# A change to a kernel

A Trainium2 kernel in Tile. Each change is traced through the code before it is run; then its result is given, and at the end why.

## The inputs

From the reference program:

~~~python
D_MODEL = 1024
BATCH = 1
SEQ = 2048
DEPTH = 2
DEC_BATCH = 8
DEC_SEQ = 4
PAST_LEN = 4096
PAGE_SIZE = 128
N_A_LAYERS = DEPTH // 2
N_B_LAYERS = DEPTH - N_A_LAYERS
EXPAND = 2
BRANCH_WIDTH = EXPAND * D_MODEL
A_HEADS = 4
A_KEY_WIDTH = D_MODEL // 2
A_HEAD_DK = A_KEY_WIDTH // A_HEADS
A_HEAD_DV = BRANCH_WIDTH // A_HEADS
A_GATE_RANK = 16
A_GATE_NORMALIZER = 16.0
A_CHUNK = 64
A_IN_WIDTH = 2 * A_KEY_WIDTH + 2 * BRANCH_WIDTH + A_GATE_RANK
B_HEAD_DIM = 64
B_HEADS = BRANCH_WIDTH // B_HEAD_DIM
B_KV_HEADS = 4
B_GROUP = B_HEADS // B_KV_HEADS
B_KV_WIDTH = B_KV_HEADS * B_HEAD_DIM
B_IN_WIDTH = 2 * BRANCH_WIDTH
WINDOW = 128
SWA_BLOCK = 128
ROPE_THETA = 10000.0
RMS_EPS = 1e-6
kernel_name = 'yoco_gla_swa_sink_decoder_step'
_drawn_inputs = setup_inputs
def setup_inputs(seed: int = 0) -> dict:
    key = jax.random.key(seed)
    ks = jax.random.split(key, 24)
    def nrm(k, shape, scale):
        return jax.random.normal(k, shape, jnp.float32) * scale
    win_buf = min(WINDOW, PAST_LEN)
    return {
        'x_prompt': nrm(ks[0], (BATCH, SEQ, D_MODEL), 1.0),
        'x_sample': nrm(ks[1], (DEC_BATCH, DEC_SEQ, D_MODEL), 1.0),
        'state_gla': nrm(ks[2], (N_A_LAYERS, DEC_BATCH, A_HEADS, A_HEAD_DK, A_HEAD_DV), 0.5),
        'cache_swa_k': nrm(ks[3], (DEC_BATCH, win_buf, B_KV_HEADS, B_HEAD_DIM), 1.0),
        'cache_swa_v': nrm(ks[4], (DEC_BATCH, win_buf, B_KV_HEADS, B_HEAD_DIM), 1.0),
        'a_norm': 1.0 + nrm(ks[5], (N_A_LAYERS, D_MODEL), 0.02),
        'a_w_in': nrm(ks[6], (N_A_LAYERS, D_MODEL, A_IN_WIDTH), D_MODEL ** -0.5),
        'a_w_gate2': nrm(ks[7], (N_A_LAYERS, A_GATE_RANK, A_KEY_WIDTH), A_GATE_RANK ** -0.5),
        'a_b_gate': nrm(ks[8], (N_A_LAYERS, A_KEY_WIDTH), 0.1),
        'a_out_norm': 1.0 + nrm(ks[9], (N_A_LAYERS, A_HEAD_DV), 0.02),
        'a_w_out': nrm(ks[10], (N_A_LAYERS, BRANCH_WIDTH, D_MODEL), BRANCH_WIDTH ** -0.5),
        'kv_norm': 1.0 + nrm(ks[11], (D_MODEL,), 0.02),
        'w_k': nrm(ks[12], (D_MODEL, B_KV_WIDTH), D_MODEL ** -0.5),
        'w_v': nrm(ks[13], (D_MODEL, B_KV_WIDTH), D_MODEL ** -0.5),
        'k_norm': 1.0 + nrm(ks[14], (B_HEAD_DIM,), 0.02),
        'b_norm': 1.0 + nrm(ks[15], (N_B_LAYERS, D_MODEL), 0.02),
        'b_w_in': nrm(ks[16], (N_B_LAYERS, D_MODEL, B_IN_WIDTH), D_MODEL ** -0.5),
        'b_q_norm': 1.0 + nrm(ks[17], (N_B_LAYERS, B_HEAD_DIM), 0.02),
        'b_sinks': nrm(ks[18], (N_B_LAYERS, B_HEADS), 0.5),
        'b_w_out': nrm(ks[19], (N_B_LAYERS, BRANCH_WIDTH, D_MODEL), BRANCH_WIDTH ** -0.5),
    }
def setup_inputs(seed=0):
    import zlib
    import numpy as np
    out = dict(_drawn_inputs(seed))
    spreads = {}
    factors = {'a_out_norm': 5.524,
     'kv_norm': 2.755,
     'k_norm': 2.936,
     'b_norm': 8.0,
     'b_q_norm': 8.0,
     'b_sinks': 58.857}
    for name, (base, spread) in spreads.items():
        noise = np.random.default_rng([zlib.crc32(name.encode()), seed]).standard_normal(out[name].shape)
        drawn = base * np.exp(spread * noise) if base else spread * noise
        out[name] = __import__('jax').numpy.asarray(drawn.astype(out[name].dtype))
    for name, factor in factors.items():
        out[name] = (out[name] * factor).astype(out[name].dtype)
    return out
~~~

## The kernel

This version passes the check below. Parts that the changes do not touch are left out, as marked.

~~~python
from contextlib import ExitStack
import numpy as np
import concourse.bass as bass
import concourse.tile as tile
from concourse import mybir
from concourse.masks import make_identity
F32 = mybir.dt.float32
F16 = mybir.dt.float16
BF16 = mybir.dt.bfloat16
U8 = mybir.dt.uint8
AF = mybir.ActivationFunctionType
ALU = mybir.AluOpType
# ... lines 13 to 15 left out
P = 128
D = 1024
SEQ = 2048
NCH = SEQ // P
NBL = 4
KT = D // P
AH, DK, DV = 4, 128, 512
RANK = 16
HD = 64
NKV = 4
GRP = 8
NS, TS = 8, 4
SMP = NS * TS
WIN = 128
PAST = 4096
# ... lines 31 to 33 left out
SU = 1024.0
SW = 1024.0
DESC = 1.0 / (SU * SW)
SQ = 64.0
# ... lines 38 to 52 left out
PR = (1, 4, 2, 0)
# ... lines 54 to 64 left out
def _body(tc, nc, cp, sb, ps, dr, i, o):
# ... lines 66 to 69 left out
    def T(tag, shape, dt, bufs=None):
        return sb.tile(shape, dt, tag=tag, name=nm(tag), **({} if bufs is None else {"bufs": bufs}))
    def PT(tag, shape, dt=F32, bufs=1):
        return ps.tile(shape, dt, tag=tag, name=nm(tag), bufs=bufs)
    def C(tag, shape, dt):
        return cp.tile(shape, dt, tag=tag, name=tag)
# ... lines 76 to 81 left out
    def mm(*a, **k):
        return order(nc.tensor.matmul(*a, **k))
    def tp(*a):
        return order(nc.tensor.transpose(*a))
    def later(dst, src, q=None):
        tc.keep_in_program_order((q or nc.sync).dma_start(dst, src))
# ... lines 88 to 101 left out
    idh = C("idh", [P, P], F16)
# ... lines 103 to 109 left out
    def gain(t, src, load):
        load(t, src.rearrange("(k p) -> p k", p=P))
        dve.tensor_scalar(t, t, SW, None, ALU.mult)
    gs_a, gs_kv, gs_b = (C(n, [P, KT], F32) for n in ("gsa", "gskv", "gsb"))
    gs_o = C("gso", [P, 4], F32)
# ... lines 115 to 123 left out
    def weave(main, fill):
        main, fill = list(main), list(fill)
        done = 0
        for n, f in enumerate(main):
            f()
            upto = len(fill) * (n + 1) // len(main)
            for g in fill[done:upto]:
                g()
            done = upto
        for g in fill[done:]:
            g()
    def run(steps):
        for f in steps:
            f()
    def mix(a, b):
        out = []
        weave([lambda f=f: out.append(f) for f in a], [lambda f=f: out.append(f) for f in b])
# ... lines 141 to 152 left out
    def split(dst, src, sc=None, eng=dve, put=lambda x: x):
# ... lines 154 to 164 left out
    class Unit:
# ... lines 166 to 172 left out
        def raw(self, half, raw=None):
# ... lines 174 to 176 left out
            for n, (off, w, src) in enumerate(self.parts):
# ... lines 178 to 182 left out
                sync.dma_start(
                    raw.rearrange("p (k c) -> p k c", c=ncol)[:, :, off : off + w],
                    src[half * nk * P : (half + 1) * nk * P].rearrange("(k p) c -> p k c", p=P),
                )
            return raw
        def convert(self, half, raw, dst, put=lambda x: x):
            ncol, gs = self.ncol, self.gs
            nk = 512 // ncol
            if gs is None:
                split((dst(0), dst(1)), raw, SW, put=put)
                return
            for n in range(nk):
                d = slice(n * ncol, (n + 1) * ncol)
                k = self.kts[half * nk + n]
                split((dst(0)[:, d], dst(1)[:, d]), raw[:, d], gs[:, k : k + 1], put=put)
        def load(self, half, raw=None):
            if self.t is None:
                self.t = T("W", [P, 2, 1024], F16, NW)
            self.convert(half, self.raw(half) if raw is None else raw, lambda hl: self.t[:, hl, half * 512 : half * 512 + 512])
        def prepare(self):
            uniq[0] += 1
            self.pre = dr.tile([P, 2, 1024], F16, tag=f"pre{uniq[0]}", name=f"pre{uniq[0]}")
            def one(half):
                raw = self.raw(half)
                flush()
                def rest():
                    t = T("pst", [P, 2, 512], F16, 2)
                    self.convert(half, raw, lambda hl: t[:, hl], tc.keep_in_program_order)
# ... lines 211 to 216 left out
        def __call__(self, k, hl, s):
            return self.t.rearrange("p z (k c) -> p z k c", c=self.ncol)[:, hl, k, s]
    ALL = slice(0, None)
    class Cols:
        def __init__(self, w, c0, ncol, gs, ng):
            self.per = 1024 // ncol
            self.units = []
            for u in range(w.shape[0] // P // self.per):
# ... lines 225 to 230 left out
        def __call__(self, kt, hl, s=ALL):
            return self.units[kt // self.per](kt % self.per, hl, s)
        def cols(self, n):
            return [lambda kt, hl, x=x: self(kt, hl, slice(x * P, (x + 1) * P)) for x in range(n)]
    PASSES = ((0, 0), (0, 1), (1, 0))
    def proj_steps(out, lhs, rhs, nk, per=4):
        todo = [(k, n, a, b) for k in range(nk) for n, (a, b) in enumerate(PASSES)]
        box = []
        def step(part):
            if not box:
                box.append(out())
            for k, n, a, b in part:
                mm(box[0], lhs(k, a), rhs(k, b), start=k == 0 and n == 0, stop=k == nk - 1 and n == 2)
        return [lambda part=todo[x : x + per]: step(part) for x in range(0, len(todo), per)], box
    def norm_T(xh, n, dst, flat=False):
# ... lines 246 to 251 left out
        xt = [T("ogT", [P, D], F16, 2) for _ in range(2)]
        for half in range(2):
            cs = slice(half * 512, half * 512 + 512)
            split((xt[0][:n, cs], xt[1][:n, cs]), xh[half], r[:n, 0:1])
        for hl in range(2):
            if flat:
                sync.dma_start(dst(hl), xt[hl][:n])
            else:
                sync.dma_start(dst(hl), xt[hl][:n], transpose=True)
    room = T("uT", [P, 8, 512], F32, 4)
    uT = [T("uT", [P, KT, 2, 512], F16, 4) for _ in range(NBL - 1)] + [None]
    uTs = C("uTs", [P, KT, 2, SMP], F16)
    wg_raw = T("E", [P, KT, RANK], F32, 2)
    nc.scalar.dma_start(wg_raw, i["a_w_in"][0, :, 5120:5136].rearrange("(k p) c -> p k c", p=P))
    wg = T("ogTs", [P, KT, 6 * RANK], F16, 1)
    w2 = T("w2", [6 * RANK, 512], F16, 1)
    gl = T("gl", [6 * RANK, NBL, 512], F16, 1)
    gls = C("gls", [6 * RANK, SMP], F16)
    def split_wg():
        pool.tensor_tensor(wg_raw, wg_raw, gs_a.unsqueeze(2).to_broadcast([P, KT, RANK]), ALU.mult)
# ... lines 272 to 275 left out
    w2_raw = T("pst", [6 * RANK, 512], F32, 2)
    def load_w2(n):
        pool.dma_start(w2_raw[n * RANK : (n + 1) * RANK], i["a_w_gate2"][0])
    def split_w2():
        raw = w2_raw
        act(w2, raw, AF.Copy, scale=SW)
        lo = slice(2 * RANK, 4 * RANK)
        dve.scalar_tensor_tensor(w2[lo], raw[lo], SW, w2[lo], ALU.mult, ALU.subtract)
    def glow_mm(pg, u, s):
        for k in range(KT):
            for b in range(2):
                mm(pg[: 6 * RANK, s], wg[:, k, :], u[:, k, b, s], start=k == 0 and b == 0, stop=k == KT - 1 and b == 1)
    def glow(u, n, dst, pg=None):
        if pg is None:
            pg = PT("tr", [P, 512], bufs=2)
            glow_mm(pg, u, slice(0, n))
        act(dst, pg[: 6 * RANK, :n], AF.Copy, scale=DESC * SQ)
        lo = slice(4 * RANK, 6 * RANK)
        dve.scalar_tensor_tensor(dst[lo], pg[lo, :n], DESC * SQ, dst[lo], ALU.mult, ALU.subtract)
    def logs(g, h, n, bt, between=None):
        pz = PT("tr", [P, 512], bufs=2)
        mm(pz[:, :n], w2[:, h * P : (h + 1) * P], g, start=True, stop=True)
        t = T("E", [P, 512], F32, 2)
        sc = 1.0 / (SQ * SW)
# ... lines 300 to 308 left out
    def decays(g, h, between=None):
        d1, dt = T("bt", [P, 512], F32, 2), T("bt", [P, 512], F32, 2)
        logs(g, h, 512, d1, between)
        out, at = {1: d1}, [0]
        def pair(m):
            k = 512 // m
            two = out[m // 2].rearrange("p (b z) -> p b z", z=2)
            out[m] = dt[:, at[0] : at[0] + k]
            pool.tensor_tensor(out[m], two[:, :, 0], two[:, :, 1], ALU.mult)
            at[0] += k
# ... lines 319 to 321 left out
        run(steps)
        return out
    class Norm:
        def __init__(self, c, x, tags, side):
            self.c, self.x, self.tags, self.side = c, x, tags, side
# ... lines 327 to 332 left out
            for half in range(2):
                sync.dma_start(self.xh[half], i["x_prompt"][0, self.c * P : (self.c + 1) * P, half * 512 : half * 512 + 512])
        def square(self):
            ss = T("ss", [P, 3], F32, 4)
            act(T("og", [P, 512], BF16, 1), self.xh[0], AF.Square, accum_out=ss[:, 0:1])
            if self.side:
                act(T("og", [P, 512], BF16, 1), self.xh[1], AF.Square, accum_out=ss[:, 1:2])
            else:
                dve.tensor_tensor_reduce(T("S", [P, 512], F32, 1), self.xh[1], self.xh[1], 1.0, 0.0, ALU.mult, ALU.add, ss[:, 1:2])
            dve.tensor_tensor(ss[:, 2:3], ss[:, 0:1], ss[:, 1:2], ALU.add)
            self.r = rsqrt(ss[:, 2:3], P, 1.0 / D / SU / SU, EPS / SU / SU)
        def split(self):
            self.xt = [T(tag, [P, D], F16, 2) for tag in self.tags]
# ... lines 346 to 351 stand in the diff
                sync.dma_start(uT[c // 4][:, :, hl, c % 4 * P : c % 4 * P + P], self.xt[hl], transpose=True)
    def u_steps(j):
        def chunk(c):
            if uT[j] is None:
                uT[j] = T("uT", [P, KT, 2, 512], F16, 4)
            t = T("W", [P, D], F32, NW)
            xh = [t[:, :512], t[:, 512:]]
            for half in range(2):
                sync.dma_start(xh[half], i["x_prompt"][0, j * 512 + c * P : j * 512 + (c + 1) * P, half * 512 : half * 512 + 512])
            norm_T(xh, P, lambda hl: uT[j][:, :, hl, c * P : (c + 1) * P])
        return behind([lambda c=c: chunk(c) for c in range(4)], 20)
    def glow_u(j):
        glow(uT[j], 512, gl[:, j])
    xs_in = i["x_sample"].flatten_outer_dims()
    def us_step():
# ... lines 367 to 369 left out
        norm_T(xh, SMP, lambda hl: uTs[:, :, hl, :])
# ... lines 371 to 373 left out
    def head_weights(h):
# ... lines 375 to 379 left out
        w.q = lambda kt, hl: w.qk[kt // 4](kt % 4, hl, slice(0, P))
        w.k = lambda kt, hl: w.qk[kt // 4](kt % 4, hl, slice(P, 2 * P))
        w.v = Cols(w_in, 1024 + h * DV, 512, gs_a, KT)
        w.g = Cols(w_in, 3072 + h * DV, 512, gs_a, KT)
        return w
    class Blk:
# ... lines 386 to 388 left out
        def qk_steps(self):
            out = []
            for w, at in ((self.w.q, 1), (self.w.k, 0)):
                st, box = proj_steps(lambda: PT("pj", [P, 512], bufs=2), w, lambda k, b: uT[self.j][:, k, b, :], KT)
                def fin(at=at, box=box):
                    if at:
                        self.kq = T("KQ", [P, 2, 512], F32, 1)
                    act(self.kq[:, at], box[0], AF.Copy, scale=DESC * SQ)
                out += st + [fin]
            def lg():
                self.dec = decays(gl[:, self.j], self.h)
            if self.h == 0:
                out.insert(2, lambda: glow_u(self.j))
            return out[:4] + [lg] + out[4:]
        def qk_first(self):
            pt = [PT("pj", [P, 512], bufs=2) for _ in range(2)]
# ... lines 405 to 420 stand in the diff
            def dec():
                self.dec, steps = decays(gl[:, 0], self.h, first)
                return steps
            return low, chunk, fin, dec
        def vg_steps(self, c, which_=(0, 1)):
            out = []
            for which in which_:
                w = (self.w.v, self.w.g)[which]
                st, box = proj_steps(lambda: PT("pj", [P, 512], bufs=2), lambda k, a: uT[self.j][:, k, a, c * P : (c + 1) * P], w, KT)
                def fin(which=which, box=box):
                    if which == 0:
                        v = T("v", [P, 2, 512], F16, 4)
                        split((v[:, 0], v[:, 1]), box[0], DESC * SQ)
                        self.v[c] = v
                    else:
                        s = T("sg", [P, 512], F32, 4)
                        act(s, box[0], AF.Silu, scale=DESC)
# ... lines 438 to 440 left out
        def product(self, tag="E"):
            E = self.E = T(tag, [P, 512], F32, 2)
            dve.tensor_tensor(E, self.kq[:, 1], self.kq[:, 0], ALU.mult)
        def level_steps(self, early=False):
            box = {}
            def diag_2():
# ... lines 447 to 449 left out
                pd = PT("lev", [P, 512])
                for c in range(4):
                    for a in range(2):
                        mm(pd[:, c : c + 1], X[:, a, c * P : (c + 1) * P], one_h, start=a == 0, stop=a == 1)
                dve.tensor_tensor(Sv, idf.unsqueeze(1).to_broadcast([P, 4, P]), pd[:, :4].unsqueeze(2).to_broadcast([P, 4, P]), ALU.mult)
            def diag_1():
                X = box["X"] = T("X", [P, 2, 512], F16, 2)
                if early:
                    dve.tensor_tensor(self.kq[:, 1], self.kq[:, 1], self.dec[1], ALU.mult)
                    split((X[:, 0], X[:, 1]), self.E, SST / (SQ * SQ))
            def diag():
                self.product()
                diag_1()
                split((box["X"][:, 0], box["X"][:, 1]), self.E, SST / (SQ * SQ))
                diag_2()
                dve.tensor_tensor(self.kq[:, 1], self.kq[:, 1], self.dec[1], ALU.mult)
# ... lines 466 to 468 left out
            def level_1(li, m):
                kq = self.kq
                NB = 256 // m
                halves = kq.rearrange("p a (B z m) -> p a B z m", z=2, m=m)
# ... lines 473 to 481 left out
            def level_2(li, m):
                S, X = self.S, box.pop(m)
                pl = PT("lev", [P, 512])
                for c in range(4):
                    for n, (a, b) in enumerate(PASSES):
                        mm(
# ... lines 488 to 498 left out
            ls = list(reversed(list(enumerate(LEVELS))))
# ... lines 500 to 503 left out
        def decay_steps(self):
            def qe_():
# ... lines 506 to 508 left out
                split((qe[:, 0], qe[:, 1]), self.kq[:, 1])
            def ke_():
                kx = T("X", [P, 2, 512], F16, 2)
                split((kx[:, 0], kx[:, 1]), self.kq[:, 0])
                ke = self.ke = T("ke", [P, 2, 512], F16, NG)
                sync.dma_start(ke.rearrange("p a (c d) -> p (a c) d", d=P), kx.rearrange("p a x -> p (a x)"), transpose=True)
            def sh_():
                Sh = self.Sh = T("Sh", [P, 2, 512], F16, NG)
                split((Sh[:, 0], Sh[:, 1]), self.S, SST / (SQ * SQ))
            return behind([qe_, ke_, sh_], 300)
        def chunk_steps(self, c):
            s = slice(c * P, (c + 1) * P)
# ... lines 521 to 524 left out
            def kv():
                v = self.v[c]
                pkv = PT("kv", [P, 512])
                for n, (a, b) in enumerate(PASSES):
                    mm(pkv, self.ke[:, a, s], v[:, b], start=n == 0, stop=n == 2)
# ... lines 530 to 536 left out
            def out():
                v = self.v[c]
                po = box["po"] = PT("o", [P, 512], bufs=2)
                for n, (a, b) in enumerate(PASSES):
                    mm(po, self.Sh[:, a, s], v[:, b], start=n == 0, stop=first and n == 2)
                if not first:
                    sh = box["old"][1]
                    for n, (a, b) in enumerate(PASSES):
                        mm(po, self.qe[:, a, s], sh[:, b], start=False, stop=n == 2)
            def upd():
                sn = box["sn"]
                if last:
                    fin = T("E", [P, 512], F32, 2)
                    act(fin, sn, AF.Copy, scale=1.0 / (SQ * SQ))
                    sync.dma_start(o["st_p"][0, 0, h], fin)
                else:
                    snh = T("sth", [P, 2, 512], F16, 2)
                    split((snh[:, 0], snh[:, 1]), sn, SST / (SQ * SQ))
# ... lines 555 to 577 left out
    def sproj_steps(tiles, nk, act_hi_lo, kts=None, bank=("pj", 2)):
# ... lines 579 to 593 left out
        def total(dst, x0, x1, scale):
            for a in range(x0, x1, 1):
                if a == x0 or a % 8 == 0:
                    b = min(x1, a // 8 * 8 + 8)
                    src = box[a // 8][:, a % 8 : b - a // 8 * 8]
# ... lines 599 to 607 left out
    class SampleA:
# ... lines 609 to 622 left out
        def steps(self):
# ... lines 624 to 673 left out
            def stack():
# ... lines 675 to 690 left out
                po = bx["po"] = PT("o", [P, 512], bufs=2)[:, : 8 * SMP].rearrange("p (x z t) -> p x z t", z=2, t=SMP)
                for x in range(4):
                    mm(po[:, x, 0], vst[:, x * P : (x + 1) * P], bx["Sh"], start=x == 0, stop=False, skip_group_check=True)
            def seq(b):
# ... lines 695 to 702 left out
                sh = T("pst", [P, 2, 512], F16, 2)
                split((sh[:, 0], sh[:, 1]), sr, SST)
                ts = slice(b * TS, (b + 1) * TS)
                for x in range(4):
                    vs = slice(x * P, (x + 1) * P)
                    mm(bx["po"][:, x, :, ts], sh[:, 0, vs], bx["qe"][:, :, ts], start=False, stop=False, skip_group_check=True)
                    mm(bx["po"][:, x, 0, ts], sh[:, 1, vs], bx["qe"][:, 0, ts], start=False, stop=b == NS - 1 and x == 3, skip_group_check=True)
                km = T("skn", [96, P], F16, 2)
                dve.tensor_scalar(km, bx["kst"], bm[:, b : b + 1], None, ALU.mult)
                pkv = PT("kv", [P, 512])
                mm(pkv, km, bx["vst"], start=True, stop=True)
                act(sr, sr, AF.Copy, scale=bx["d"][4][:, b : b + 1])
                dve.scalar_tensor_tensor(sr, pkv, 1.0 / (SQ * SQ), sr, ALU.mult, ALU.add)
# ... lines 716 to 719 left out
            def fin():
                po = bx["po"]
                ob = T("pst", [P, 2, 4, SMP], F32, 2)
                ot, sq = ob[:, 0], ob[:, 1]
                act(ot, po[:, :, 1], AF.Copy)
                dve.tensor_tensor(ot, po[:, :, 0], ot, ALU.add)
                act(sq, ot, AF.Square)
                pq = PT("tr", [SMP, 1], bufs=2)
                for x in range(4):
                    mm(pq, sq[:, x], onef[:, 0:1], start=x == 0, stop=x == 3)
# ... lines 730 to 735 left out
                pr = PT("tr", [P, SMP], bufs=2)
                mm(pr, onef[:SMP], dg, start=True, stop=True)
# ... lines 738 to 741 left out
            return [diag, lambda: level(1, 1), lambda: level(0, 2), mid, stack] + [lambda b=b: seq(b) for b in range(NS)] + [fin]
    def out_w(w, half, gs):
        return Cols(w, half * 512, 512, gs, 4)
    class KV(Cols):
        def __init__(self):
            self.per = 2
            kv = NKV * HD
            rows = [slice(u * 2 * P, (u + 1) * 2 * P) for u in range(KT // 2)]
            self.units = [Unit([(0, kv, i["w_k"][x]), (kv, kv, i["w_v"][x])], 2 * kv, gs_kv, [2 * u, 2 * u + 1], NKV) for u, x in enumerate(rows)]
    kvw = KV()
    class GroupW:
        def __init__(self, g):
            self.kv = [kvw] if g == 0 else []
            self.q = Cols(i["b_w_in"][0], g * 512, 512, gs_b, KT)
            self.g = Cols(i["b_w_in"][0], BW + g * 512, 512, gs_b, KT)
# ... lines 757 to 760 left out
    gw = [GroupW(g) for g in range(NKV)]
    tags = ["pst"]
    UP = [4 * (m // 2) + m % 2 for m in range(8)]
    def form_steps(m):
        b, f = {}, {}
        def load():
            two = T("KQ", [P, 2, 512], F32, 1)
            for n, (r, z) in enumerate(((0, 0), (0, 1), (1, 0), (1, 1))):
# ... lines 769 to 773 left out
        def put(n):
            def sub(x, y):
                t = T("sth", [P, 512], F32, 2)
                pool.tensor_tensor(t, x, y, ALU.subtract)
                f[n] = t
            if n == 2:
                sub(b[0, 1], b[0, 0])
            elif n == 1:
                sub(b[1, 1], f[2])
            elif n == 4:
                sub(b[1, 1], b[0, 1])
            elif n == 6:
                sub(b[1, 0], f[1])
            t = T(tags[0], [P, 2, 512], F16, 2)
            tags.append(tags.pop(0))
            split((t[:, 0], t[:, 1]), f[n], SWB)
            pool.dma_start(wfd[n][:, m], t)
        return behind([load] + [lambda n=n: put(n) for n in (0, 2, 1, 3, 6, 5, 4)], 200)
    prep = [f for w in gw for f in w.prepare()] + behind([flush], 200) + [f for m in range(8) for f in form_steps(m)]
    def some(n=2):
        out = prep[:n]
        del prep[:n]
        return out
    def rope_table(n, w, hf):
        H2 = HD // 2
        N2 = NCH // 2
        t = T("pst", [P, N2, HD], F32, 2)
        sync.dma_start(t, i["c_rope"][w, :, hf * N2 : (hf + 1) * N2])
        g = gq[:, n, :].unsqueeze(1)
        if w == 0:
            pool.tensor_tensor(t, t, g.to_broadcast([P, N2, HD]), ALU.mult)
        else:
            pool.tensor_tensor(t[:, :, :H2], t[:, :, :H2], g[:, :, H2:].to_broadcast([P, N2, H2]), ALU.mult)
            pool.tensor_tensor(t[:, :, H2:], t[:, :, H2:], g[:, :, :H2].to_broadcast([P, N2, H2]), ALU.mult)
# ... lines 808 to 811 left out
    qk_low, qk_chunk, qk_gl, qk_dec = cur.qk_first()
    bgate = C("bgate", [P, 2 * AH], F32)
    lvm = T("lvm", [P, 7, 256], U8, 1)
    lvf = T("pst", [P, 7, 64], F32, 2)
# ... lines 816 to 821 left out
    us = [
        Norm(c, x, tags, False)
        for c, (x, tags) in enumerate(((("st", "sth"), ("ogT", "ogT")), (("st", "sth"), ("ke", "ke")), (("v", "v"), ("qe", "qe")), (("v", "v"), ("Sh", "Sh"))))
    ]
    us += [Norm(4 + c, x, tags, True) for c, (x, tags) in enumerate(((None, ("ogT", "ogT")), (None, ("sth", "sth")), (("sg", "sg"), ("ogT", "ogT")), (("sg", "sg"), ("sth", "sth"))))]
    units = [(u, half) for w in (hw[0].qk, hw[0].v.units, hw[0].g.units) for u in w for half in range(2)]
    raws, free = [], [room[:, x] for x in range(8)]
    def fetch(n=1):
        for _ in range(n):
# ... lines 831 to 833 left out
    def ready(n=1):
        for _ in range(n):
            u, half = units[made[0]]
            u.load(half, raws[made[0]])
            if made[0] < 8:
                free.append(raws[made[0]])
            made[0] += 1
    pin[0] = True
    us[0].load()
    fetch()
    us[1].load()
    fetch(2)
    us[2].load()
    fetch()
    us[3].load()
    fetch(7)
    us[0].square()
# ... lines 851 to 876 stand in the diff
    split_w2()
    dve.tensor_scalar(bgate[:, AH:], bgate[:, :AH], SQ * SW, None, ALU.mult)
    us[4].load()
    us[5].load()
    qk_low(3)
# ... lines 882 to 888 stand in the diff
    one, two = cur.level_steps(True)
    dec_ = cur.decay_steps()
    chain = [[one[0], dec[0], one[1], dec[1]]]
    for n in range(2, 8):
        chain.append([two[n - 2], one[n]] + dec[n : n + 1] + [ready] + [x.square for x in us[n + 2 : n + 3] if n < 6])
    chain.append([two[6], dec_[0], ready, two[7], dec_[1], dec_[2]] + [f for x in us[4:] for f in (x.split, x.turn)])
    main = [f for c in range(4) for f in cur.vg_steps(c, (0,))] + cur.vg_steps(0, (1,))
    gone = 0
    for n, fs in enumerate(chain):
        upto = 7 + 3 * n if n else 4
        run(main[gone:upto])
        gone = upto
        run(fs)
    run(main[gone:])
    pin[0] = False
    fixed[0] = False
    wo, wo1 = (out_w(i["a_w_out"][0], half, gs_o) for half in range(2))
    box_o = {}
    def wo_aside():
        box_o["first"] = T("uT", [P, 4, 8, P], F16, 4)
# ... lines 909 to 914 stand in the diff
    sparts = []
    for n, (h, j) in enumerate(blocks):
        nxt = None
        if n + 1 < len(blocks):
            h2, j2 = blocks[n + 1]
            nxt = Blk(h2, j2, hw[h2])
        side = []
        if n == 0:
            side = u_steps(2)
        elif n == 1:
            side = u_steps(3) + [us_step]
        lv = nxt.level_steps() if nxt else []
        last = j == NBL - 1
        late = j == 0 and h > 0
        if n > 0:
            weave(cur.vg_steps(0, (0,) if late else (0, 1)), prev_tail)
# ... lines 931 to 934 left out
        if nxt and n > 0:
            run(nxt.qk_steps())
        if late:
            weave(cur.vg_steps(0, (1,)), [])
        if last:
            ch = [cur.chunk_steps(c) for c in range(3)]
            weave([f for c in range(1, 4) for f in cur.vg_steps(c, (0,))], ch[0] + lv[:3] + ch[1][:3] + lv[3:5] + ch[2][:3])
            run(hw[h + 1].v.steps() if h + 1 < AH else wo.steps()[4:])
            for c in range(1, 4):
                weave(cur.vg_steps(c, (1,)), (ch[c - 1][3:] if c > 1 else []) + lv[3 + c * 2 : 5 + c * 2])
            for f in ch[2][3:]:
                f()
            run(hw[h + 1].g.steps() if h + 1 < AH else wo1.steps()[8:])
        else:
            for c in range(3):
                if n == len(blocks) - 2:
                    if c == 0:
# ... lines 952 to 1015 stand in the diff
            prev_tail += sparts[:4]
            del sparts[:4]
            if nxt is None:
                prev_tail += sparts
        cur = nxt
    def a_out(c):
        ot, hs = [], []
        def load():
            for q in range(4):
                ot.append(box_o["first"][:, q] if c == 0 else T(("sg", "v")[c % 2], [P, 8, P], F16, 4))
                sync.dma_start(ot[q], ogd[c][:, q % 2, q // 2 * 8 : q // 2 * 8 + 8])
        def fin(half, pp):
            cs = slice(half * 512, half * 512 + 512)
# ... lines 1029 to 1037 left out
            if c >= NCH - 4:
                norm_T(hs, P, lambda hl: ud[cc][:, hl], flat=True)
                return
            if cc == 0:
                uT[c // 4] = T("uT", [P, KT, 2, 512], F16, 4)
            u = uT[c // 4]
            norm_T(hs, P, lambda hl: u[:, :, hl, cc * P : (cc + 1) * P])
        out = []
        for half, w in enumerate((wo, wo1)):
            st, box = proj_steps(lambda half=half: PT(("pj", "o")[half], [P, 512], bufs=2), lambda k, a: ot[k // 8 * 2 + a][:, k % 8, :], w, 16)
            out.append(st + [lambda half=half, box=box: fin(half, box[0])])
        return load, out
    def out_sample(tiles, half, finish_s, kts=None, sc=OSC):
        st, total = sproj_steps(tiles, len(kts or range(16)), lambda: ogTs[0], kts, (("lev", "kv")[half], 1))
        def fin():
            t = T(("ssg", "sqk")[half], [P, 4, SMP], F32, 1)
            total(t, 0, 4, sc)
            pt = PT("tr", [SMP, 512], bufs=2)
            for x in range(4):
                tp(pt[:, x * P : (x + 1) * P], t[:, x, :], idf)
            finish_s(half, pt)
        return st + [fin]
    def a_finish_s(half, pt):
        cs = slice(half * 512, half * 512 + 512)
# ... lines 1062 to 1064 left out
        dve.tensor_tensor(h, pt, xr, ALU.add)
        sync.dma_start(hsd[:, cs], h)
        if half == 1:
            h0 = T("E", [SMP, 512], F32, 2)
            sync.dma_start(h0, hsd[:, :512])
            norm_T((h0, h), SMP, lambda hl: uTs[:, :, hl, :])
# ... lines 1071 to 1077 left out
    for c in range(lead):
        todo += [aout[c + 1][0]] + mix(aout[c][1][0] + aout[c][1][1], some(few if c else 0))
    weave(prev_tail, todo)
    tags += ["qe", "ke", "Sh"]
    for c in range(lead, tail):
        aout[c + 1][0]()
        weave(aout[c][1][0] + aout[c][1][1], some(each))
        if c == 7:
            late_s = [out_sample(w.cols(4), half, a_finish_s) for half, w in enumerate((wo, wo1))]
            for st in late_s:
                run(st[:-1])
# ... lines 1089 to 1091 left out
    def rope_mul(eng, t1, t2, src, ct, st):
        H2 = HD // 2
        sh = list(src.shape)
        hs = [sh[0], sh[1], H2]
        eng.tensor_tensor(t1, src, ct.unsqueeze(1).to_broadcast(sh), ALU.mult)
        eng.tensor_tensor(t2[:, :, :H2], src[:, :, H2:], st[:, :H2].unsqueeze(1).to_broadcast(hs), ALU.mult)
        eng.tensor_tensor(t2[:, :, H2:], src[:, :, :H2], st[:, H2:].unsqueeze(1).to_broadcast(hs), ALU.mult)
    h3 = lambda t: t.rearrange("p (h d) -> p h d", d=HD)
    KVd = [dr.tile([P, NKV, 3, P], F16, tag=f"KVd{c}", name=f"KVd{c}") for c in range(NCH)]
    skvd = dr.tile([P, NKV, SMP], F32, tag="skvd", name="skvd")
    KK = T("lvm", [P, NKV, 2, P], F16, 1)
# ... lines 1103 to 1105 left out
    class BBlk:
# ... lines 1107 to 1110 left out
        def steps(self):
            g, c, w = self.g, self.c, self.w
            u = uT[c // 4]
            ts = slice((c % 4) * P, (c % 4 + 1) * P)
            lhs = lambda k, a: u[:, k, a, ts]
            qst, qb = proj_steps(lambda: PT("pj", [P, 512], bufs=2), lhs, w.q, KT, 2)
            if g == 0:
                kst, kb = proj_steps(lambda: PT("tr", [P, 512], bufs=2), lhs, kvw, KT, 2)
            else:
                kst, kb = [], []
            gst, gb = proj_steps(lambda: PT("tr" if g else "pj", [P, 512], bufs=2), lhs, w.g, KT, 2)
            def q_norm():
# ... lines 1123 to 1126 left out
                r = rsqrt(ss, P, 1.0 / HD, EPS / DESC / DESC, 8)
                kq = T("KQ", [P, 2, 512], F32, 1)
                qn = kq[:, 0]
                dve.tensor_tensor(h3(qn), h3(qb[0]), r.unsqueeze(2).to_broadcast([P, 8, HD]), ALU.mult)
                q1 = self.q1 = kq[:, 1]
# ... lines 1132 to 1141 left out
            def k_norm():
# ... lines 1143 to 1147 left out
                act(f3(jk[:, : NKV * HD]), pk, AF.Square)
                dve.tensor_reduce(ssk[:, :NKV], f3(jk[:, : NKV * HD]), AX.X, ALU.add)
                V = T("w2", [P, NKV, 2, HD], F16, 1)
                split((V[:, :, 0], V[:, :, 1]), pv, DESC * VB)
                sync.dma_start(KVd[c][:, :, 2], V.rearrange("p g z d -> p g (z d)"))
                r = rsqrt(ssk[:, :NKV], P, 1.0 / HD, EPS / DESC / DESC, NKV)
                k3 = T("E", [P, 512], F32, 2)
                kn, t1 = f3(k3[:, : NKV * HD]), f3(k3[:, NKV * HD :])
                dve.tensor_tensor(kn, pk, r[:, :NKV].unsqueeze(2).to_broadcast([P, NKV, HD]), ALU.mult)
                t2 = f3(T("S", [P, 512], F32, 1)[:, : NKV * HD])
                rope_mul(pool, t1, t2, kn, self.rt[:, 2, :], self.rt[:, 3, :])
                pool.tensor_tensor(t1, t1, t2, ALU.add)
                if c == NCH - 1:
                    sync.dma_start(o["ckp"][0], t1)
                    vf = T("E", [P, 512], F32, 2)[:, : NKV * HD]
                    act(f3(vf), pv, AF.Copy, scale=DESC)
# ... lines 1164 to 1166 left out
                KT_ = T("og", [P, NKV * 2, P], F16, 1)
# ... lines 1168 to 1172 left out
            def gate():
                sg = self.sg = T("sg", [P, 512], F32, 4)
                act(sg, gb[0], AF.Tanh, scale=0.5 * DESC)
# ... lines 1176 to 1193 left out
        def attend_steps(self):
            g = self.g
            bx = {}
            def scores(hp):
# ... lines 1198 to 1218 left out
                pt = bx["p", hp] = T(("sth", "pst")[hp % 2], [P, 2, 2, nk, P], F16, 2)
# ... lines 1220 to 1425 left out
        for hl in range(2):
# ... lines 1427 to 1446 left out
    turn = {"raw": 0, "form": 0, "temp": 0}
# ... lines 1448 to 1451 left out
    class Pair:
# ... lines 1453 to 1468 left out
        def sums(self):
# ... lines 1470 to 1480 left out
            def put(n, z, t):
                if z == 0:
                    own = {2: ("ke", "ke"), 3: ("qe", "X"), 4: ("X", "st"), 5: ("sg", "sg")}[n]
                    self.l[n] = [T(tag, [P, 8, P], F16, BUFS.get(tag, 2)) if self.p == 0 else ring("form", FORM, [P, 8, P], F16) for tag in own]
                split([v2(q)[:, z * 512 : z * 512 + 512] for q in self.l[n]], t)
# ... lines 1486 to 1621 left out
    for p_ in range(NCH // 2):
        more = []
        if p_ + 1 < NCH // 2:
            nxt = pairs[p_ + 1]
            ld, sm = [lambda x=x, nxt=nxt: nxt.load(x) for x in (2, 3, 0, 1)], nxt.sums()
            more = ld[:2] + sm[:2] + ld[2:3] + sm[2:6]
        weave([f for n in range((3, 2, 0)[min(p_, 2)], 7) for f in pairs[p_].steps(n)], more)
# ... lines 1629 to 1637 left out
def consts():
# ... lines 1639 to 1652 left out
    madd = np.stack([np.where(k >= t, 0.0, -1e30), np.where(k <= t, 0.0, -1e30)], 1).astype(np.float32)
    s3 = np.arange(96)[:, None] % SMP
    t2 = np.arange(16)[None, :]
    lvs = np.stack([(s3 // 4 == t2 // 2) & (s3 % 4 < 2), (s3 // 2 == t2) & (s3 % 2 < 1)], 1).astype(np.float32)
    p = np.arange(P)
    smask = np.zeros((P, 2, 160), np.float32)
# ... lines 1659 to 1665 left out
    return {
# ... lines 1667 to 1669 left out
        "c_id3": np.tile(np.eye(SMP, dtype=np.float32), (3, 1)),
        "c_bm": np.tile((np.arange(SMP)[:, None] // TS == np.arange(NS)[None, :]).astype(np.float32), (3, 1)),
# ... lines 1672 to 1674 left out
        "c_rope_s": tables(PAST + np.tile(np.arange(TS), NS)),
# ... lines 1676 to 1703 left out
    for name, shape in _OUTS:
# ... lines 1705 to 1709 left out
~~~

## The check

Each version is built for the chip and then run in the instruction-level simulator with its race detector on. The run must end, and the outputs must be finite and agree with the reference within bounds. A version can fail by a data race, a semaphore race, a deadlock, NaN or inf, wrong values, a read of memory that it has not written, or a refusal by the build. The simulator fills memory that was never written with NaN and refuses most reads of bytes that still belong to an earlier tile. Tile gives a tile its slot at its first write; tiles of one tag take their slots in the order in which the code first writes them, while other ready work may be reordered; a deadlock over slots is found when the kernel is built.

## Change 1, to the kernel above

~~~diff
--- before.py
+++ after.py
@@ -346,6 +346,15 @@
             for half in range(2):
                 cs = slice(half * 512, half * 512 + 512)
                 split((self.xt[0][:, cs], self.xt[1][:, cs]), self.xh[half], self.r[:, 0:1])
+        def turn_pe(self):
+            self.pt = [PT("o", [P, KT, P], F16, bufs=2) for _ in range(2)]
+            for hl in range(2):
+                for k in range(KT):
+                    tp(self.pt[hl][:, k], self.xt[hl][:, k * P : (k + 1) * P], idh)
+        def put(self):
+            s = slice(self.c * P, self.c * P + P)
+            act(uT[0][:, :, 0, s], self.pt[0], AF.Copy)
+            dve.tensor_copy(uT[0][:, :, 1, s], self.pt[1])
         def turn(self):
             c = self.c
             for hl in range(2):
@@ -405,16 +414,17 @@
             pg = PT("tr", [P, 512], bufs=2)
             def low(c):
                 glow_mm(pg, uT[0], slice(c * P, (c + 1) * P))
-            def chunk(c):
+            def chunk(c, x):
                 s = slice(c * P, (c + 1) * P)
-                for w, t in zip((self.w.q, self.w.k), pt):
-                    for k in range(KT):
-                        for n, (a, b) in enumerate(PASSES):
-                            mm(t[:, s], w(k, a), uT[0][:, k, b, s], start=k == 0 and n == 0, stop=k == KT - 1 and n == 2)
+                w, t = (self.w.q, self.w.k)[x], pt[x]
+                for k in range(KT):
+                    for n, (a, b) in enumerate(PASSES):
+                        mm(t[:, s], w(k, a), uT[0][:, k, b, s], start=k == 0 and n == 0, stop=k == KT - 1 and n == 2)
+                if c == 3:
+                    if x == 0:
+                        self.kq = T("KQ", [P, 2, 512], F32, 1)
+                    dve.tensor_scalar(self.kq[:, 1 - x], t, DESC * SQ, None, ALU.mult)
             def first():
-                self.kq = T("KQ", [P, 2, 512], F32, 1)
-                for at, t in zip((1, 0), pt):
-                    dve.tensor_scalar(self.kq[:, at], t, DESC * SQ, None, ALU.mult)
                 self.product("st")
             def fin():
                 glow(uT[0], 512, gl[:, 0], pg)
@@ -851,26 +861,37 @@
     ready()
     us[0].split()
     split_wg()
-    us[0].turn()
     us[1].square()
+    us[0].turn_pe()
+    us[0].put()
     ready(2)
     us[1].split()
-    us[1].turn()
+    ready()
     fetch(2)
+    qk_low(0)
+    qk_chunk(0, 0)
+    us[1].turn_pe()
     run([lambda n=n: load_w2(n) for n in range(3)])
     us[2].square()
-    ready()
+    us[1].put()
+    qk_chunk(0, 1)
     run([lambda n=n: load_w2(n) for n in range(3, 6)])
     us[2].split()
-    us[2].turn()
+    qk_low(1)
+    qk_chunk(1, 0)
+    us[2].turn_pe()
     us[3].square()
+    us[2].put()
+    qk_chunk(1, 1)
     small()
-    ready(2)
+    ready()
     us[3].split()
-    us[3].turn()
-    for c in range(3):
-        qk_low(c)
-        qk_chunk(c)
+    qk_low(2)
+    qk_chunk(2, 0)
+    us[3].turn_pe()
+    ready()
+    us[3].put()
+    qk_chunk(2, 1)
     for n in (3, 2, 2):
         ready(2)
         fetch(n)
@@ -882,7 +903,8 @@
     qk_gl()
     masks()
     ready(1)
-    qk_chunk(3)
+    qk_chunk(3, 0)
+    qk_chunk(3, 1)
     dec = qk_dec()
     us[6].load()
     us[7].load()
@@ -909,6 +931,56 @@
         t = T("uT", [P, 4, 2, 1024], F16, 4)
         for u in range(4):
             wo1.units[u].t = t[:, u]
+    madd = C("madd", [P, 2, P], BF16)
+    nsink = C("nsink", [P, NKV * GRP], F32)
+    gq = C("gq", [P, 2, HD], F32)
+    lvs = C("lvs", [96, 2, 16], U8)
+    id3 = C("id3", [96, SMP], F32)
+    bm = C("bm", [96, NS], F32)
+    onef = T("spp", [P, P], F32, 1)
+    smask = C("smask", [P, 2, 160], BF16)
+    rts = C("rts", [SMP, 4, HD], F32)
+    sel = T("sq1", [GRP, P], F32, 1)
+    skT = C("skT", [GRP, NKV], F32)
+    sinkr = C("sinkr", [P, NKV], F32)
+    held = {}
+    def hold(name, shape):
+        held[name] = T("pst", shape, F32, 2)
+        later(held[name], i["c_" + name])
+    def get_1():
+        for t, src in ((gs_o, i["a_out_norm"][0]), (gs_kv, i["kv_norm"]), (gs_b, i["b_norm"][0])):
+            later(t, src.rearrange("(k p) -> p k", p=P))
+        for x_, g in enumerate((i["b_q_norm"][0], i["k_norm"])):
+            later(gq[:, x_, :], g.partition_broadcast(P))
+        hold("madd", [P, 2, P])
+        hold("lvs", [96, 2, 16])
+    def use_1():
+        for t in (gs_o, gs_kv, gs_b):
+            dve.tensor_scalar(t, t, SW, None, ALU.mult)
+        dve.tensor_copy(madd, held["madd"])
+        dve.tensor_copy(lvs, held["lvs"])
+    def get_2():
+        later(nsink, i["b_sinks"][0].partition_broadcast(P))
+        later(id3, i["c_id3"])
+        later(bm, i["c_bm"])
+        hold("smask", [P, 2, 160])
+        for x_ in range(4):
+            later(rts[:, x_, :], i["c_rope_s"][x_ % 2])
+        later(sel, i["c_sel"])
+        later(skT, i["b_sinks"][0].rearrange("(g r) -> r g", r=GRP))
+    def use_2():
+        dve.tensor_scalar(nsink, nsink, -1.0, None, ALU.mult)
+        dve.tensor_copy(smask, held["smask"])
+        H2 = HD // 2
+        for y_ in range(2):
+            x_ = 2 * y_
+            dve.tensor_tensor(rts[:, x_, :], rts[:, x_, :], gq[:SMP, y_, :], ALU.mult)
+            dve.tensor_tensor(rts[:, x_ + 1, :H2], rts[:, x_ + 1, :H2], gq[:SMP, y_, H2:], ALU.mult)
+            dve.tensor_tensor(rts[:, x_ + 1, H2:], rts[:, x_ + 1, H2:], gq[:SMP, y_, :H2], ALU.mult)
+        psk = PT("tr", [P, NKV], bufs=2)
+        nc.tensor.matmul(psk, sel, skT, start=True, stop=True)
+        dve.tensor_scalar(sinkr, psk, 8.0, None, ALU.mult)
+    pool.memset(onef, 1.0)
     blocks = [(h, j) for h in range(AH) for j in range(NBL)]
     prev_tail = []
     samp = None
@@ -952,64 +1024,21 @@
                         wo_aside()
                     more = (wo1.steps()[:8] + wo.steps()[:4])[c * 4 : c * 4 + 4]
                 else:
-                    more = side[c * 2 : c * 2 + 2] if n < 2 else some(PR[j])
+                    more = side[c * 2 : c * 2 + 2] if n < 2 and n + c < 2 else some(PR[j]) if n > 1 else []
                 at = (0, 3, 6, 8) if n else (0, 0, 4, 8)
                 weave(cur.vg_steps(c + 1, (0, 1) if n else (1,)), mix(cur.chunk_steps(c) + lv[at[c] : at[c + 1]], sparts[(0,3,7)[c]:(3,7,99)[c]]) + more)
+                if n < 3 and c == 1:
+                    (get_1, get_2, use_2)[n]()
+                if n == 1 and c == 0:
+                    use_1()
                 if n == 0 and c == 0:
-                    run(nxt.qk_steps())
+                    weave(nxt.qk_steps(), side[2:])
                 if j == NBL - 2 and h + 1 < AH and c == 0:
                     hw[h + 1] = head_weights(h + 1)
                     for u in hw[h + 1].qk:
                         for f in u.steps():
                             f()
             sparts = []
-        if n == 0:
-            gain(gs_o, i["a_out_norm"][0], later)
-            gain(gs_kv, i["kv_norm"], later)
-            gain(gs_b, i["b_norm"][0], later)
-            def bf_const(name, shape):
-                f = T("pst", shape, F32, 2)
-                later(f, i["c_" + name])
-                t = C(name, shape, BF16)
-                dve.tensor_copy(t, f)
-                return t
-            madd = bf_const("madd", [P, 2, P])
-            nsink = C("nsink", [P, NKV * GRP], F32)
-            later(nsink, i["b_sinks"][0].partition_broadcast(P))
-            dve.tensor_scalar(nsink, nsink, -1.0, None, ALU.mult)
-            gq = C("gq", [P, 2, HD], F32)
-            for x_, g in enumerate((i["b_q_norm"][0], i["k_norm"])):
-                later(gq[:, x_, :], g.partition_broadcast(P))
-            lvs = C("lvs", [96, 2, 16], U8)
-            f_ = T("pst", [96, 2, 16], F32, 2)
-            later(f_, i["c_lvs"])
-            dve.tensor_copy(lvs, f_)
-            id3 = C("id3", [96, SMP], F32)
-            later(id3, i["c_id3"])
-            bm = C("bm", [96, NS], F32)
-            later(bm, i["c_bm"])
-            onef = T("spp", [P, P], F32, 1)
-            pool.memset(onef, 1.0)
-            smask = bf_const("smask", [P, 2, 160])
-            rts = C("rts", [SMP, 4, HD], F32)
-            for y_ in range(2):
-                for z_ in range(2):
-                    x_ = 2 * y_ + z_
-                    later(rts[:, x_, :], i["c_rope_s"][z_])
-                    if z_ == 0:
-                        dve.tensor_tensor(rts[:, x_, :], rts[:, x_, :], gq[:SMP, y_, :], ALU.mult)
-                    else:
-                        H2 = HD // 2
-                        dve.tensor_tensor(rts[:, x_, :H2], rts[:, x_, :H2], gq[:SMP, y_, H2:], ALU.mult)
-                        dve.tensor_tensor(rts[:, x_, H2:], rts[:, x_, H2:], gq[:SMP, y_, :H2], ALU.mult)
-            sel = T("sq1", [GRP, P], F32, 1)
-            later(sel, i["c_sel"])
-            skT = C("skT", [GRP, NKV], F32)
-            later(skT, i["b_sinks"][0].rearrange("(g r) -> r g", r=GRP))
-            psk = PT("tr", [P, NKV], bufs=2)
-            nc.tensor.matmul(psk, sel, skT, start=True, stop=True)
-            sinkr = C("sinkr", [P, NKV], F32)
-            dve.tensor_scalar(sinkr, psk, 8.0, None, ALU.mult)
         prev_tail = cur.chunk_steps(3) + (nxt.decay_steps() if nxt else [])
         if j == NBL - 1:
             sparts = samp.steps()
~~~

### Trace

1. Hunks in order.
 - `Norm.turn_pe` and `put`: two PSUM tiles of tag "o", [P, 8, 128] F16; they read `xt` and `idh`, and write `uT[0]`.
 - `qk_first.chunk(c, x)`: one of the two "pj" tiles per call; "KQ" is now created and filled at c == 3.
 - Prologue: DMA transposes of `us[0..3]` go; PE transposes, `qk_low` and `qk_chunk` are interleaved; the `ready` calls move.
 - `qk_chunk(3, 0)` and `(3, 1)` replace `qk_chunk(3)`.
 - Constants move in front of the block loop as `get_1`, `use_1`, `get_2`, `use_2`, with tag "pst" held through `hold`.
 - Block loop: a new `more` expression, `weave(nxt.qk_steps(), side[2:])`, and calls of the get/use functions. The old `if n == 0` constants block goes.

2. Is `turn_pe` legal? `PT("o", [P, KT, P], F16, bufs=2)` is 8·128·2 = 2048 bytes, one bank. Printed PSUM tags are pj 2, tr 2, o 2, lev 1, kv 1, which make 8 banks. Input and output are both F16, and the Trainium skill's PSUM page says a transpose writes its input dtype uncast. Its pairing of 2-byte elements does no harm here: each run is 128 unit-step elements starting at k·256 bytes. The write of `idh` lies in lines 103 to 109, left out, so it is not judged. Index check: `pt[hl][:, k]` holds row d = k·128 + p by token, the layout that `uT[0][:, :, hl, s]` had from the DMA.

3. Do the "o" slots rotate without a cycle? First trip: 0.turn_pe takes both slots, and 0.put reads both (ScalarE one bank, VectorE the other). 1.turn_pe stands after 0.put, 2 after `us[1].put()`, 3 after `us[2].put()`. No second pair is asked for before the readers of the first are issued. ScalarE and VectorE read different banks, and each read depends on its own transposes.

4. Are the q/k weights loaded before `qk_chunk(0, 0)`? `w.q` uses `w.qk[kt // 4]`, two units, so four halves. `ready` counts: 1, then 2, then 1 before `fetch(2)`, total 4, exactly enough. Later: `ready()` after `small()` gives 5, another after 3.turn_pe gives 6; before the change 1+2+1+2 = 6. The three trips of `ready(2)` give 12, `ready(1)` 13, and the chain's seven give 20. Units: 2 + 4 + 4 = 10, 20 halves. This agrees; the order of `free` inside `fetch` is left out.

5. Does interleaving break accumulation in `pg` or `pt`? Each (c, x) call runs 24 matmuls to completion on `t[:, s]`, with start only at k == 0, n == 0. The next column group's start clears written bits of the bank, not data, and no earlier group is still open there. `pg`, `pt[0]`, `pt[1]` and "o" are separate banks. `split_wg()` and `us[0].put()` both stand ahead of `qk_low(0)`. At c == 3 the VectorE reads `pt[0]` while the PE fills `pt[1]`, a different bank. `self.kq` is written in both halves before `first()` calls `product`. Nothing wrong is left here.

6. Constants: is each loaded before use? `get_1` at n = 0, c = 1 loads gs_o, gs_kv, gs_b, gq and holds madd and lvs in the two "pst" slots. `use_1` at n = 1, c = 0 scales and copies them, freeing both. `get_2` at n = 1, c = 1 holds smask; `use_2` at n = 2, c = 1 reads it. `some(...)` now starts only at n > 1, so `prepare` conversions with gs_kv and gs_b come after `use_1`. At n = 2, c = 0 the `some(...)` steps share "pst" with smask, leaving one slot to rotate. `rts` uses gq from `get_1`. The sample head's constants are needed after n = 3. The order holds.

7. Now the `more` line: `side[c * 2 : c * 2 + 2] if n < 2 and n + c < 2 else some(PR[j]) if n > 1 else []`. Before the change, n = 0 took side[0:2] and [2:4] (four chunks of `u_steps(2)`), and n = 1 took [0:2], [2:4], [4:6] (four chunks of `u_steps(3)`, then `us_step`). Run by hand after it:
 - n = 0, c = 0: side[0:2]; then `weave(nxt.qk_steps(), side[2:])` runs chunks 2 and 3.
 - n = 0, c = 1: 0 + 1 < 2, so side[2:4] runs chunks 2 and 3 again.
 - n = 0, c = 2: [].
 - n = 1, c = 0: 1 < 2, side[0:2], chunks 0 and 1 of `uT[3]`.
 - n = 1, c = 1: 2 < 2 is false, n > 1 is false, so [].
 - n = 1, c = 2: [] as well.

8. Is the repetition at n = 0 harmful? It reloads and rewrites the same columns of `uT[2]` with the same values through "W" and "ogT" tiles. It is waste, not a wrong value.

9. Who then runs side[2:] of n = 1? The only other printed use is `if n == 0 and c == 0: ... side[2:]`, which excludes n = 1. At n = 2, `side = []` replaces the list. Lines 931 to 934 are left out and unchanged; the old loop consumed all five entries without them. `behind` is left out too, but the old slices need the list to have at most six entries, and four chunks plus `us_step` fit. So chunks 2 and 3 of `u_steps(3)` and `us_step` are never called.

10. Who else writes those bytes? `uT[3]` is created in `chunk` as `T("uT", [P, KT, 2, 512], F16, 4)`, and only chunks c = 0 and c = 1 write, columns 0 to 255. The four "uT" slots went to `room`, `uT[0]`, `uT[1]`, `uT[2]`, so `uT[3]` must reuse a released slot. Nothing writes columns 256 to 511 before the first reader.

11. First reader: at n = 2, `nxt` is block (0, 3), and `run(nxt.qk_steps())` executes `mm(..., uT[self.j][:, k, b, :], ...)` with j = 3, all 512 columns. `glow_u(3)` also reads `glow(uT[j], 512, ...)`. Half of that operand is unwritten under this tile, its bytes left from an earlier owner of the slot. That read happens on every schedule.

12. Second place: `us_step` calls `norm_T(xh, SMP, lambda hl: uTs[:, :, hl, :])`. The other printed write of `uTs` is in `a_finish_s`, after layer A. The sample part of layer A would therefore read `uTs` before any write; its projection lines are left out. Whether the builder already objects to such a tile is not shown.

13. Weighing. The PSUM transposes, the `ready` count and the constants close. The lost tail of `side` at n = 1 does not: it is certain on every schedule, and first met in program order at the q/k projection of block (0, 3), with unwritten columns in a reused slot. `uTs` follows. The forecast is a refused read of memory not written by its tile; a build refusal over `uTs`, or NaN, is the lesser alternative.

Verdict before the run: it reads memory that it has not written, or goes out of bounds (chance of passing: 5 in 100).

### Result

The version read memory that it had not written, or went out of bounds.

~~~text
RuntimeError: Attempt to read data for sbuf tensor uT_340_2019 (id: 271) accessed memory that's potentially conflicting with
  - uT_1_150 (line 71, 
~~~

## Trying a fix

Steps 7, 9, 10 and 11 found it: `uT_340_2019` is likely `uT[3]`, and `uT_1_150` likely `room`, the earlier owner of its slot; the message is cut there. Block 1 must again take all its `side` slices, and block 0 only its first.

~~~diff
--- before.py
+++ after.py
@@ -1025,5 +1025,5 @@
                     more = (wo1.steps()[:8] + wo.steps()[:4])[c * 4 : c * 4 + 4]
                 else:
-                    more = side[c * 2 : c * 2 + 2] if n < 2 and n + c < 2 else some(PR[j]) if n > 1 else []
+                    more = side[c * 2 : c * 2 + 2] if n == 1 or n + c == 0 else some(PR[j]) if n > 1 else []
                 at = (0, 3, 6, 8) if n else (0, 0, 4, 8)
                 weave(cur.vg_steps(c + 1, (0, 1) if n else (1,)), mix(cur.chunk_steps(c) + lv[at[c] : at[c + 1]], sparts[(0,3,7)[c]:(3,7,99)[c]]) + more)
~~~

At n = 1 the slices [0:2], [2:4] and [4:6] run again, so all columns of `uT[3]` and `uTs` are written before their readers. At n = 0 the first slice and `side[2:]` cover `uT[2]` once. Both "pst" slots are held from `get_1` to `use_1`, but a deadlock over slots is found when the kernel is built, and the failing version got past the build. The code before the change filled both tiles at the same places, which favours a pass. Chance of passing: 84 in 100.

The patched version passed the check.

The pass confirms that the new selection of slices cures the fault, with no order added beyond the data that the readers need; the patched version was not run on a chip. It gives up no part of the change, only the repeat of chunks 2 and 3 at n = 0. The printed code shows no other place to mend. The owners of `uT_340_2019` and `uT_1_150` rest on left-out naming lines, and no run tested the other hunks alone. Which entries a slice of `side` holds rests on `behind`, which is left out. The code before the change filled `uT[3]` and `uTs` at the places that the patch restores, but it did not hold two "pst" tiles from block 0 into block 1. It was therefore no evidence on the "pst" risk.

## Why change 1 failed

The rule that decides is stated under the check: the simulator refuses most reads of bytes that still belong to an earlier tile, and it refused this one. Before the change, `side[c * 2 : c * 2 + 2] if n < 2` protected these lines, because its three slices at n = 1 ran every entry before the q/k projection of block (0, 3). A chip would be harmed: the projections would multiply stale bytes (not run).

The trace in hindsight. The forecast before the first run was right. Step 7 decided it by running the condition for n = 0 and n = 1; steps 9 to 11 carried the lost entries to the projection of block (0, 3).

The failing result shows that neither `behind` nor the left-out lines restore the missing chunks, a doubt in step 9, and that the build does not refuse first, a doubt in steps 12 and 13. The pass of the patched version agrees with steps 2 to 6 in the simulator, without testing each hunk alone.

The second fault, `uTs` without `us_step`, was never reported by a run. It is gone in the patched version: side[4:6] runs `us_step` at n = 1, c = 2.

To carry over. When a change re-slices a list of steps across loop trips, write out for each (n, c) which entries run. Every entry must run at least once before the bytes that it writes are read, above all where a new `side[2:]` covers one block only.
